# A change to a kernel

A Trainium2 kernel in Tile for eight cores. Each change is traced through the code before it is run; then its result is given, and at the end why.

## The inputs

From the reference program:

~~~python
D_MODEL = 2048
BATCH = 1
SEQ = 512
DEPTH = 2
CHUNK = 64
N_MEM = 256
N_A_LAYERS = DEPTH // 2
N_B_LAYERS = DEPTH - N_A_LAYERS
D_RNN = 3 * D_MODEL // 4
RNN_BLOCK = 128
N_RNN_BLOCKS = D_RNN // RNN_BLOCK
CONV_WIDTH = 4
LRU_C = 8.0
SB_HEAD_DIM = 128
D_SB = 3 * D_MODEL // 4
N_SB_HEADS = D_SB // SB_HEAD_DIM
N_MEM_HEADS = 4
MEM_HEAD_DIM = 128
D_MEM = N_MEM_HEADS * MEM_HEAD_DIM
D_MIX = D_RNN + D_MEM
Q_BLOCK = 128
EPS = 1e-6
kernel_name = "yoco_rglru_stickbreaking_memory_trunk"
_drawn_inputs = setup_float32
def setup_float32(seed: int = 0) -> dict:
    key = jax.random.key(0)
    ks = jax.random.split(key, 24)
    f32 = jnp.float32
    def normal(k, shape, scale):
        return jax.random.normal(k, shape, f32) * scale
    def gain(k, shape):
        return 1.0 + 0.02 * jax.random.normal(k, shape, f32)
    a_pow = jax.random.uniform(ks[13], (N_A_LAYERS, D_RNN), f32, 0.9, 0.999)
    s = a_pow ** (1.0 / LRU_C)
    lru_lambda = jnp.log(s) - jnp.log1p(-s)
    return {
        "x": normal(ks[0], (BATCH, SEQ, D_MODEL), 1.0),
        "mem": normal(ks[1], (BATCH, N_MEM, D_MODEL), 1.0),
        "mem_norm": gain(ks[2], (D_MODEL,)),
        "w_mem_kv": normal(ks[3], (DEPTH, D_MODEL, 2 * D_MEM), D_MODEL ** -0.5),
        "norm_a": gain(ks[4], (N_A_LAYERS, D_MODEL)),
        "w_in_a": normal(ks[5], (N_A_LAYERS, D_MODEL, 2 * D_RNN + 2 * D_MEM), D_MODEL ** -0.5),
        "conv_w": normal(ks[6], (N_A_LAYERS, CONV_WIDTH, D_RNN), CONV_WIDTH ** -0.5),
        "conv_b": normal(ks[7], (N_A_LAYERS, D_RNN), 0.01),
        "w_rec_gate": normal(ks[8], (N_A_LAYERS, N_RNN_BLOCKS, RNN_BLOCK, RNN_BLOCK), RNN_BLOCK ** -0.5),
        "b_rec_gate": normal(ks[9], (N_A_LAYERS, D_RNN), 0.01),
        "w_in_gate": normal(ks[10], (N_A_LAYERS, N_RNN_BLOCKS, RNN_BLOCK, RNN_BLOCK), RNN_BLOCK ** -0.5),
        "b_in_gate": normal(ks[11], (N_A_LAYERS, D_RNN), 0.01),
        "lru_lambda": lru_lambda,
        "w_out_a": normal(ks[12], (N_A_LAYERS, D_MIX, D_MODEL), D_MIX ** -0.5),
        "kv_norm": gain(ks[14], (D_MODEL,)),
        "w_kv": normal(ks[15], (D_MODEL, 2 * D_SB), D_MODEL ** -0.5),
        "norm_b": gain(ks[16], (N_B_LAYERS, D_MODEL)),
        "w_in_b": normal(ks[17], (N_B_LAYERS, D_MODEL, 2 * D_SB + 2 * D_MEM), D_MODEL ** -0.5),
        "w_out_b": normal(ks[18], (N_B_LAYERS, D_SB + D_MEM, D_MODEL), (D_SB + D_MEM) ** -0.5),
        "final_norm": gain(ks[19], (D_MODEL,)),
    }
def setup_float32(seed=0):
    import zlib
    import numpy as np
    out = dict(_drawn_inputs(seed))
    spreads = {}
    factors = {'mem_norm': 8.0,
     'norm_a': 6.601,
     'b_rec_gate': 8.0,
     'b_in_gate': 8.0,
     'kv_norm': 8.0,
     'norm_b': 8.0,
     'final_norm': 2.916}
    for name, (base, spread) in spreads.items():
        noise = np.random.default_rng([zlib.crc32(name.encode()), seed]).standard_normal(out[name].shape)
        drawn = base * np.exp(spread * noise) if base else spread * noise
        out[name] = __import__('jax').numpy.asarray(drawn.astype(out[name].dtype))
    for name, factor in factors.items():
        out[name] = (out[name] * factor).astype(out[name].dtype)
    return out
def setup_inputs():
    return {k: jnp.asarray(v).astype(jnp.bfloat16) for k, v in setup_float32(0).items()}
~~~

## The kernel

This version passes the check below. Lines that stand in the diff are not repeated here, as marked.

~~~python
import ml_dtypes
import numpy as np
import concourse.bass as bass
import concourse.tile as tile
from concourse import mybir
BF = mybir.dt.bfloat16
F32 = mybir.dt.float32
H = mybir.dt.float16
ALU = mybir.AluOpType
AF = mybir.ActivationFunctionType
AX = mybir.AxisListType
D = 2048
EPS = 1e-6
SCALE = 128 ** -0.5
ALL8 = ("core_a", "core_b", "hbm")
CH = [(0, 256), (256, 256)]
GRP = [[0, 1], [2], [3]]
def input_shard_spec():
    return {
        "w_mem_kv": ("core_a", None, ("core_b", "hbm")),
        "w_out_a": (None, None, ALL8),
        "w_out_b": (None, None, ALL8),
        "final_norm": (ALL8,),
    }
def kernel(tc, ins, outs):
    nc = tc.nc
    with (
        tc.sbuf_pool(name="per", bufs=1) as per,
        tc.sbuf_pool(name="wk", bufs=2) as wk,
        tc.psum_pool(name="ps", bufs=2) as ps,
    ):
        E = mybir.EngineType
        with tc.manual_schedule(engines={E.PE, E.Activation, E.DVE, E.Pool, E.SP}):
            body(tc, nc, ins, outs[0], per, wk, ps)
def run(g):
    for _ in g:
        pass
class Weaver:
    def __init__(self):
        self.bgs = []
    def spawn(self, g):
        self.bgs.append([g, 0])
    def step(self, b):
        if callable(b[1]):
            assert b[1]()
            b[1] = 0
        n = next(b[0], None)
        if n is None:
            self.bgs.remove(b)
            return False
        b[1] = n if callable(n) else b[1] + n
        return True
    def tick(self, w):
        for b in list(self.bgs):
            if callable(b[1]):
                if not b[1]():
                    continue
                b[1] = 0
            b[1] -= w
            while not callable(b[1]) and b[1] <= 0 and self.step(b):
                pass
    def join(self, g):
        for b in list(self.bgs):
            if b[0] is g:
                while self.step(b):
                    pass
    def main(self, g):
        for w in g:
            self.tick(w)
def hook(g, n, fn):
    for i, w in enumerate(g):
        yield w
        if i + 1 == n:
            fn()
def body(tc, nc, ins, out, per, wk, ps):
    V, S, G, PE = nc.vector, nc.scalar, nc.gpsimd, nc.tensor
    def P(shape, dt, name):
        return per.tile(shape, dt, name=name)
    def acc(name):
        return ps.tile([128, 2, 256], F32, name=name, tag="acc", bufs=2)
    def misc(shape, dt, name):
        return ps.tile(shape, dt, name=name, tag="misc", bufs=2)
    def obank(name):
        return ps.tile([128, 2, 128], F32, name=name, tag="oo", bufs=2)
    def tp(shape, name, dt=H):
        return ps.tile(shape, dt, name=name, tag="tp", bufs=2)
    pid = nc.sync.partition_id()
    hi = pid // 6
    off_x = nc.sync.snap(pid * 256 + hi * 1536)
    off_g = nc.sync.snap(pid * 256 + hi * 512 + 1536)
    off_k = nc.sync.snap(pid % 6 * 256)
    off_v = nc.sync.snap(off_k + 1536)
# ... lines 93 to 99 stand in the diff
    cbt = nc.inline_tensor(np.concatenate([eye, later], axis=1).astype(ml_dtypes.bfloat16), "cbt")
    sel = np.zeros((8, 128, 4), np.float32)
    for r in range(8):
        rec = 1.0 if r < 6 else 0.0
        sel[r, :, 0] = -rec / 16.0
        sel[r, :, 1] = (1.0 - rec) * 0.5
        sel[r, :, 2] = rec * -0.5
    selt = nc.inline_tensor(sel.reshape(1024, 4), "selt")
    consts = P([128, 256], BF, "consts")
    S.dma_start(out=consts[:], in_=cbt[:, :])
    ident, nmask = consts[:, 0:128], consts[:, 128:256]
    selc = P([128, 4], F32, "selc")
    def nat(name):
        return wk.tile([128, D], BF, name=name, tag="nat", bufs=4)
    def W(name):
        return P([128, 16, 256], BF, name)
    def kview(ap):
        return ap.rearrange("(k p) n -> p k n", p=128)
    last = []
    def load(dst, src):
        i = nc.sync.dma_start(out=dst, in_=src)
        if len(last) >= 4:
            tc.add_manual_dep(i.ins, last[-4].ins.name,
                              mybir.DependencyInfo(mybir.DependencyClass.Sync, mybir.DependencyReason.DATA),
                              reason="keep the DMA queues short")
        last.append(i)
    def load_w(w, view, step=4):
        for k in range(0, 16, step):
            load(w[:, k:k + step, :], view[:, k:k + step, :])
    def load_t(t, view):
        for j in range(2):
            load(t[:, 1024 * j:1024 * j + 1024], view[:, 1024 * j:1024 * j + 1024])
    xf, mf = ins["x"][0], ins["mem"][0]
    wmk = wk.tile([128, 16, 256], BF, name="wmk", tag="wmk", bufs=1)
    wax, wag, woa = W("wax"), W("wag"), W("woa")
    raw = {n: W(n) for n in ("wkk", "wkv", "wbq", "wbg")}
    wkk, wkv, wbq, wbg = (raw[n][:].bitcast(H) for n in ("wkk", "wkv", "wbq", "wbg"))
    xo = P([128, 4, 256], BF, "xo")
    wri = P([128, 2, 2, 128], BF, "wri")
    fg = P([128, 256], BF, "fg")
    pt = P([128, 128], BF, "pt")
    ptb = P([16, 128], BF, "ptb")
    V.memset(pt[:], 0.0)
# ... lines 143 to 148 stand in the diff
    for n in ["conv_b", "b_rec_gate", "b_in_gate", "lru_lambda"]:
        S.dma_start(out=ptb[row:row + 2, :],
                    in_=ins[n][0, bass.ds(off_ks, 256)].rearrange("(u p) -> u p", u=2))
        row += 2
    mt = [nat(f"mt{i}") for i in range(2)]
# ... lines 154 to 159 stand in the diff
    load(mt[1][:, 1024:2048], mf[128:256, 1024:2048])
    load_w(wmk, wmv)
    for i in range(2):
        load_t(xt[i], xf[128 * i:128 * i + 128, :])
    load_w(wax, wia[:, :, bass.ds(off_x, 256)])
    nc.sync.dma_start(out=selc[:], in_=selt[bass.ds(off_s, 128), :])
    nc.sync.dma_start(out=wri[:, 0], in_=ins["w_rec_gate"][0, bass.ds(off_b, 2)].rearrange("u p n -> p u n"))
    nc.sync.dma_start(out=wri[:, 1], in_=ins["w_in_gate"][0, bass.ds(off_b, 2)].rearrange("u p n -> p u n"))
    load_w(wag, wia[:, :, bass.ds(off_g, 256)])
    for i in range(2, 4):
        xt.append(nat(f"xt{i}"))
        load_t(xt[i], xf[128 * i:128 * i + 128, :])
    kvv = kview(ins["w_kv"][:, :])
    wib = kview(ins["w_in_b"][0])
    load_w(raw["wkk"], kvv[:, :, bass.ds(off_k, 256)])
    load_w(woa, kview(ins["w_out_a"][0]))
    load(xo[:], xf[:, bass.ds(off_d, 256)].rearrange("(a p) n -> p a n", p=128))
    load_w(raw["wbq"], wib[:, :, bass.ds(off_x, 256)])
    load_w(raw["wkv"], kvv[:, :, bass.ds(off_v, 256)])
    load_w(raw["wbg"], wib[:, :, bass.ds(off_g, 256)])
    load(fg[:], ins["final_norm"][:].partition_broadcast(128))
    identh = P([128, 128], H, "identh")
    ident32 = P([128, 128], F32, "ident32")
    ones32 = P([128, 128], F32, "ones32")
    ones1 = P([128, 1], BF, "ones1")
    mhalf = P([128, 2], F32, "mhalf")
    V.memset(ones32[:], 1.0)
    V.memset(ones1[:], 1.0)
    V.memset(mhalf[:], -0.5)
# ... lines 189 to 198 stand in the diff
    c1, c2 = P([128, 2], F32, "c1"), P([128, 2], F32, "c2")
    cdg = P([128, 8, 128], BF, "cdg")
    def lru_params():
        t = tp([128, 16], "prm_ps2", BF)
        PE.transpose(t[:], ptb[:], ident[0:16, 0:16])
        V.tensor_copy(out=prm[:, 64:80], in_=t[:])
        S.activation(la1[:], lam, AF.Abs)
        S.activation(la2[:], la1[:], AF.Exp, scale=-1.0)
        S.activation(la1[:], la2[:], AF.Ln, bias=1.0)
        V.tensor_scalar(hb[:], prm[:, BR:BR + 4], 0.5, None, op0=ALU.mult)
        V.tensor_scalar(sp[:], lam, -1.0, 0.0, op0=ALU.mult, op1=ALU.max)
        for i in range(8):
            V.tensor_scalar(cdg[:, i, :], ident, prm[:, CW + i:CW + i + 1], None, op0=ALU.mult)
        V.tensor_add(sp[:], sp[:], la1[:])
        V.tensor_scalar(c1[:], sp[:], -8.0, None, op0=ALU.mult)
        V.tensor_scalar(c2[:], sp[:], -4.0, None, op0=ALU.mult)
# ... lines 215 to 221 stand in the diff
        return f[:, w * g:w * g + w].rearrange("p (r n) -> p r n", r=8)
    ydst = [yall[0][:], half(yall[1], 0), half(yall[1], 1)]
    fdst = [hall[0][:], half(hall[1], 0), half(hall[1], 1)]
    def split(dst, src):
        d = dst.rearrange("p (t s) -> p t s", s=2)
        V.tensor_scalar(d[:, :, 0], src, 1.0 / D, None, op0=ALU.mult)
        V.scalar_tensor_tensor(d[:, :, 1], src, 1.0 / D, d[:, :, 0], op0=ALU.mult, op1=ALU.subtract)
    def rstd_of(ssq, n, name, scale=1.0):
        ms = wk.tile([128, 2], F32, name=f"ms_{name}", tag="ms")
        rs = P([128, 2], F32, f"rs_{name}")
        V.tensor_scalar(ms[:, 0:n], ssq, scale, EPS, op0=ALU.mult, op1=ALU.add)
        G.tensor_tensor(rs[:, 0:n], ms[:, 0:n], mhalf[:, 0:n], op=ALU.pow)
        return rs
    def rows(rs, nt, name):
        dg = wk.tile([128, 2, 128], F32, name=f"dg{name}", tag="sq")
        rp = misc([128, 256], F32, f"rp{name}")
        for t in range(nt):
            V.tensor_scalar(dg[:, t, :], ident32[:], rs[:, t:t + 1], None, op0=ALU.mult)
            PE.matmul(rp[:, 128 * t:128 * t + 128], lhsT=ones32[:], rhs=dg[:, t, :], start=True, stop=True)
# ... lines 241 to 259 stand in the diff
                                 tiles[i][:, 128 * (k0 + k):128 * (k0 + k) + 128], ident)
                yield 1
            for k in range(4):
                gcol = prm[:, gain + k0 + k:gain + k0 + k + 1]
                if k0 % 8:
                    S.activation(dst[:, k0 + k, :], t[:, k, :], AF.Copy, scale=gcol)
                else:
                    V.tensor_scalar(dst[:, k0 + k, :], t[:, k, :], gcol, None, op0=ALU.mult)
    def proj(a, w, src, n):
        for u in range(2):
            for k in range(16):
# ... lines 271 to 316 stand in the diff
            s = free.pop(0)
# ... lines 318 to 344 stand in the diff
        vms = P([128, 2, 2, 2, 128], H, "vms")
        def mem_values(layer):
            t = tp([128, 2, 2, 128], f"vt{layer}")
            for u in range(2):
                for m in range(2):
                    PE.transpose(t[:, u, m, :],
                                 kvall[:, bass.ds(par + 4 * layer + 2, 1), 256 * u + 128 * m:256 * u + 128 * m + 128]
                                 .rearrange("p a n -> p (a n)"), identh)
            V.tensor_scalar(vms[:, layer], t[:], selc[:, 1:2], None, op0=ALU.mult)
        xh = P([128, 2, 3 + 512], H, "xh")
        V.memset(xh[:, :, 0:3], 0.0)
        hprev = [None, None]
        ctx = [dict() for _ in CH]
# ... lines 358 to 368 stand in the diff
            ag = acc(f"ag{c}")
# ... lines 370 to 387 stand in the diff
                gt = misc([128, 2, 256], F32, f"gt{c}{u}")
                for q in range(2):
# ... lines 390 to 396 stand in the diff
            for u in range(2):
                S.activation(aa[:, u, :], tr[:, 0, u, :], AF.Exp, bias=c2[:, u:u + 1], scale=c2[:, u:u + 1])
# ... lines 399 to 432 stand in the diff
        def out_a(c):
            t0, n = CH[c]
            nt = n // 128
            ah = acc(f"ah{c}")
            for j in range(2):
                for t in range(nt):
                    PE.matmul(ah[:, j, 128 * t:128 * t + 128], lhsT=xo[:, t0 // 128 + t, 128 * j:128 * j + 128],
                              rhs=ident, start=(t == 0), stop=False)
                for k in range(16):
                    r, u = k // 2, k % 2
                    PE.matmul(ah[:, j, :], lhsT=woa[:, k, 128 * j:128 * j + 128],
                              rhs=yall[c][:, r, n * u:n * u + n], start=False, stop=(k == 15))
                    yield 1
            hm = P([128, 2 * n + 2 * nt], H, f"hm{c}")
            sq = wk.tile([128, 2, 256], BF, name=f"sq{c}", tag="sq")
            S.activation(sq[:], ah[:], AF.Square)
            V.tensor_copy(out=hm[:, 0:2 * n], in_=ah[:].rearrange("p u n -> p (u n)"))
            pss = misc([128, 2], F32, f"pss{c}")
            for t in range(nt):
                for j in range(2):
                    PE.matmul(pss[:, t:t + 1], lhsT=sq[:, j, 128 * t:128 * t + 128], rhs=ones1[:],
                              start=(j == 0), stop=(j == 1))
            split(hm[:, 2 * n:], pss[:, 0:nt])
            ctx[c]["got_h"] = gather(hall[c][:], hm[:])
            hms.append(hm)
        kT = P([128, 2, 512], H, "kT")
        vv = [P([128, 256], H, f"vv{j}") for j in range(4)]
        def fold(n, w, col, eng, ks=range(16)):
            for k in ks:
                eng.tensor_scalar(w[:, k, :], raw[n][:, k, :], prm[:, col + k:col + k + 1], None, op0=ALU.mult)
        def hk(c):
            n = CH[c][1]
            return lambda k: hall[c][:, k // 2, n * (k % 2):n * (k % 2) + n]
        def b_rows(c):
            n = CH[c][1]
            d = ctx[c]
            ss = wk.tile([128, 2], F32, name=f"ss{c}", tag="ss")
            V.tensor_reduce(ss[:], hall[c][:, :, 2 * n:].rearrange("p r (t s) -> p t r s", s=2), axis=AX.XY, op=ALU.add)
            rs = rstd_of(ss[:], 2, f"b{c}")
            d["R"] = rows(rs, 2, f"b{c}")
            vsc = wk.tile([128, 2], F32, name=f"vsc{c}", tag="vsc")
            V.tensor_scalar(vsc[:], rs[:], selc[:, 2:3], None, op0=ALU.mult)
            d["vsc"] = vsc
        def b_k(c):
            t0, n = CH[c]
            d = ctx[c]
            ak = acc(f"ak{c}")
            yield from hook(proj(ak, wkk, hk(c), n), 20, lambda: b_rows(c))
            for u in range(2):
                V.tensor_mul(kT[:, u, t0:t0 + n], ak[:, u, :], d["R"][:])
        def b_q(c):
            t0, n = CH[c]
            d = ctx[c]
            qT = d["qT"] = wk.tile([128, 2, 256], H, name=f"qT{c}", tag="qT")
            aq = acc(f"aq{c}")
            yield from proj(aq, wbq, hk(c), n)
            for u in range(2):
                V.tensor_mul(qT[:, u, :], aq[:, u, :], d["R"][:])
        def b_v(c):
            t0, n = CH[c]
            d = ctx[c]
            av = acc(f"av{c}")
            for t in range(n // 128):
                for k in range(16):
                    PE.matmul(av[:, t, :], lhsT=hk(c)(k)[:, 128 * t:128 * t + 128], rhs=wkv[:, k, :],
                              start=(k == 0), stop=(k == 15))
                    yield 1
                S.activation(vv[t0 // 128 + t][:], av[:, t, :], AF.Copy, scale=d["vsc"][:, t:t + 1])
            d["v"] = True
        def b_g(c):
            t0, n = CH[c]
            d = ctx[c]
            ag = acc(f"bg{c}")
            yield from proj(ag, wbg, hk(c), n)
            gr = wk.tile([128, 2, 256], F32, name=f"gr{c}", tag="gr")
            for u in range(2):
                V.tensor_mul(gr[:, u, :], ag[:, u, :], d["R"][:])
            tg = wk.tile([128, 2, 256], F32, name=f"tgb{c}", tag="tg")
            S.activation(tg[:], gr[:], AF.Tanh, scale=0.5)
            V.scalar_tensor_tensor(gr[:], tg[:], 1.0, gr[:], op0=ALU.add, op1=ALU.mult)
            d["gr"] = gr
        def stick_z(c, t, u):
            d = ctx[c]
            i = CH[c][0] // 128 + t
            nk = 128 * (i + 1)
            z = misc([128, 512], F32, f"z{c}{u}{t}")
            PE.matmul(z[:, 0:nk], lhsT=d["qT"][:, u, 128 * t:128 * t + 128], rhs=kT[:, u, 0:nk], start=True, stop=False)
            PE.matmul(z[:, nk - 128:nk], lhsT=ident, rhs=nmask, start=False, stop=True)
            kp = wk.tile([128, 512], F32, name=f"kp{c}{u}{t}", tag="a2")
            S.activation(kp[:, 0:nk], z[:, 0:nk], AF.Sigmoid, scale=-SCALE)
            return kp
        def stick_w(c, t, u, kp):
            i = CH[c][0] // 128 + t
            nk = 128 * (i + 1)
            sc = wk.tile([128, 513], F32, name=f"sc{c}{u}{t}", tag="th")
            V.memset(sc[:, nk:nk + 1], 1.0)
            V.tensor_tensor_scan(sc[:, nk - 1::-1], kp[:, nk - 1::-1], kp[:, nk - 1::-1], 1.0,
                                 op0=ALU.mult, op1=ALU.min)
            wq = wk.tile([128, 512], H, name=f"wq{c}{u}{t}", tag="sq")
            V.scalar_tensor_tensor(wq[:, 0:nk], kp[:, 0:nk], 1.0, sc[:, 1:nk + 1], op0=ALU.subtract, op1=ALU.mult)
            return wq
        def stick_t(c, t, u, wq):
            i = CH[c][0] // 128 + t
            wt = tp([128, 4, 128], f"wt{c}{u}{t}")
            for j in range(i + 1):
                PE.transpose(wt[:, j, :], wq[:, 128 * j:128 * j + 128], identh)
            ws = wk.tile([128, 4, 128], H, name=f"ws{c}{u}{t}", tag="xc")
            S.activation(ws[:, 0:i + 1, :], wt[:, 0:i + 1, :], AF.Copy)
            return ws
        def stick_pv(c, t, u, ws, pTs):
            d = ctx[c]
            i = CH[c][0] // 128 + t
            if u == 0:
                d[f"oo{t}"] = obank(f"oo{c}{t}")
            oo = d[f"oo{t}"]
            for m in range(2):
                PE.matmul(oo[:, u, :], lhsT=vms[:, 1, u, m, :], rhs=pTs[u][:, m, 128 * t:128 * t + 128],
                          start=(m == 0), stop=False)
            for j in range(i + 1):
                PE.matmul(oo[:, u, :], lhsT=vv[j][:, 128 * u:128 * u + 128], rhs=ws[:, j, :],
                          start=False, stop=(j == i))
        sent = []
        def send_y(c, t, yy, off, last_t):
            d = ctx[c]
            if c == 1:
                yy, off = wk.tile([128, 2, 128], H, name=f"yb{t + 2}", tag="yyt"), 0
            V.tensor_mul(yy[:, :, off:off + 128], d[f"oo{t}"][:], d["gr"][:, :, 128 * t:128 * t + 128])
            if last_t:
# ... lines 561 to 570 stand in the diff
            for i, (t, u) in enumerate(items):
                if i + 1 < 4:
                    kp[i + 1] = stick_z(c, *items[i + 1])
                wq = stick_w(c, t, u, kp[i])
                yield 8 + 2 * c
                if i == 3:
                    yield lambda: d["gr"] is not d["gra"]
                    send_y(c, 0, yy, 0, c == 1)
                ws = stick_t(c, t, u, wq)
                yield 4
                if i == 0:
                    yield lambda: "v" in d
                stick_pv(c, t, u, ws, pTs)
            send_y(c, 1, yy, 128, True)
        def out_b(g):
            sent[g]()
            ts = GRP[g]
            nt = len(ts)
            n = 128 * nt
            src = ydst[g]
            ab = acc(f"ab{g}")
            fm = P([128, 258 * nt], H, f"fm{g}")
            sf = wk.tile([128, 2], F32, name=f"sfl{g}", tag="l")
            for a, t in enumerate(ts):
                c = t // 2
                off = 128 * (t % 2)
                for j in range(2):
                    PE.matmul(ab[:, a, 128 * j:128 * j + 128], lhsT=hms[c][:, 256 * j + off:256 * j + off + 128],
                              rhs=ident, start=(j == 0), stop=False)
                for k in range(16):
                    r, u = k // 2, k % 2
                    PE.matmul(ab[:, a, :], lhsT=src[:, r, n * u + 128 * a:n * u + 128 * a + 128], rhs=wob[:, k, :],
                              start=False, stop=(k == 15))
                    yield 1
                sq = wk.tile([128, 256], BF, name=f"sqf{g}{t}", tag="sqf")
                S.activation(sq[:], ab[:, a, :], AF.Square, accum_out=sf[:, a:a + 1])
                V.tensor_mul(fm[:, 256 * a:256 * a + 256], ab[:, a, :], fg[:])
            split(fm[:, 256 * nt:], sf[:, 0:nt])
            ctx[0][f"got_f{g}"] = gather(fdst[g], fm[:])
        def final(g):
            ctx[0][f"got_f{g}"]()
            ts = GRP[g]
            nt = len(ts)
            hc = fdst[g]
            ss = wk.tile([128, 2], F32, name=f"sf{g}", tag="ss")
            V.tensor_reduce(ss[:, 0:nt], hc[:, :, 256 * nt:].rearrange("p r (t s) -> p t r s", s=2), axis=AX.XY, op=ALU.add)
            rs = rstd_of(ss[:, 0:nt], nt, f"f{g}")
            for a, t in enumerate(ts):
                ot = wk.tile([128, 8, 256], BF, name=f"ot{t}", tag="nat", bufs=4)
                for e in range(2):
                    o, i = ot[:, 4 * e:4 * e + 4, :], hc[:, 4 * e:4 * e + 4, 256 * a:256 * a + 256]
                    if e:
                        S.activation(o, i, AF.Copy, scale=rs[:, a:a + 1])
                    else:
                        V.tensor_scalar(o, i, rs[:, a:a + 1], None, op0=ALU.mult)
                    nc.sync.dma_start(out=out[0, 128 * t:128 * t + 128, 1024 * e:1024 * e + 1024],
                                      in_=o.rearrange("p r n -> p (r n)"))
# ... lines 628 to 670 stand in the diff
        W_.main(b_q(1))
        W_.join(B0)
        W_.spawn(B1)
        W_.main(b_v(1))
        W_.main(out_b(0))
        W_.main(b_g(1))
        W_.join(B1)
        final(0)
        for g in range(1, 3):
            run(out_b(g))
        for g in range(1, 3):
            final(g)
~~~

## The check

Each version is built for the chip and then run in the instruction-level simulator with its race detector on. The run must end, and the outputs must be finite and agree with the reference within bounds. A version can fail by a data race, a semaphore race, a deadlock, NaN or inf, wrong values, a read of memory that it has not written, or a refusal by the build. The simulator fills memory that was never written with NaN and refuses most reads of bytes that still belong to an earlier tile. Tile gives a tile its slot at its first write; tiles of one tag take their slots in the order in which the code first writes them, while other ready work may be reordered; a deadlock over slots is found when the kernel is built. The race detector takes semaphore waits and drains, with what follows from them, as order. Queue order serves between TensorE's matmuls and transposes, except in the row-tile case below; on another engine it does not order a compute instruction's write after an earlier compute instruction's read, whatever the distance. It also counts as data races, when nothing orders them, two engines on one PSUM bank and 32-partition quadrant, reads included; two matmuls from different row tiles of one tiling mode into one bank and quadrant; and two Pool instructions in which different Q7 cores both read or both write the same 16 partitions, the cores being counted from each operand's start partition. A wait on an engine's compute instruction covers its earlier compute instructions. Most reads of SBUF or PSUM bytes last written under another tensor's name are refused, padding included.

## Change 1, to the kernel above

~~~diff
--- before.py
+++ after.py
@@ -93,7 +93,6 @@
     off_b = nc.sync.snap(pid % 6 * 2)
     off_d = nc.sync.snap(pid * 256)
     off_s = nc.sync.snap(pid * 128)
-    off_ks = S.snap(S.partition_id() % 6 * 256)
     par = PE.snap(PE.partition_id() % 2)
     eye = np.eye(128, dtype=np.float32)
     later = np.where(np.arange(128)[None, :] >= np.arange(128)[:, None], -1e20, 0.0)
@@ -143,6 +142,7 @@
     for i, n in enumerate(["norm_a", "mem_norm", "kv_norm", "norm_b"]):
         v = ins[n][0] if len(ins[n].shape) == 2 else ins[n][:]
         S.dma_start(out=pt[16 * i:16 * i + 16, :], in_=v.rearrange("(k p) -> k p", p=128))
+    off_ks = S.snap(S.partition_id() % 6 * 256)
     for u in range(2):
         S.dma_start(out=ptb[4 * u:4 * u + 4, :], in_=ins["conv_w"][0, :, bass.ds(off_ks + 128 * u, 128)])
     row = 8
@@ -154,6 +154,9 @@
     xt = [nat(f"xt{i}") for i in range(2)]
     wmv = kview(ins["w_mem_kv"][0])
     wia = kview(ins["w_in_a"][0])
+    own = wk.tile([128, D], BF, name="own", tag="tr")
+    load(own[0:64, :], xf[bass.ds(nc.sync.snap(pid * 64), 64), :])
+    load(own[64:96, :], mf[bass.ds(nc.sync.snap(pid * 32), 32), :])
     load(mt[0][:, 0:1024], mf[0:128, 0:1024])
     load(mt[1][:, 0:1024], mf[128:256, 0:1024])
     load(mt[0][:, 1024:2048], mf[0:128, 1024:2048])
@@ -189,10 +192,11 @@
     V.tensor_copy(out=ident32[:], in_=ident)
     V.tensor_copy(out=identh[:], in_=ident)
     GA, GM, GK, GB, CW, CB, BR, LAM = 0, 16, 32, 48, 64, 72, 74, 78
-    prm_ps = tp([128, 64], "prm_ps", BF)
-    PE.transpose(prm_ps[:], pt[0:64, :], ident[0:64, 0:64])
     prm = P([128, 128], F32, "prm")
-    V.tensor_copy(out=prm[:, 0:64], in_=prm_ps[:])
+    def gains():
+        t = tp([128, 64], "prm_ps", BF)
+        PE.transpose(t[:], pt[0:64, :], ident[0:64, 0:64])
+        V.tensor_copy(out=prm[:, 0:64], in_=t[:])
     hb = P([128, 4], F32, "hb")
     lam = prm[:, LAM:LAM + 2]
     la1, la2, sp = P([128, 2], F32, "la1"), P([128, 2], F32, "la2"), P([128, 2], F32, "sp")
@@ -215,7 +219,8 @@
     kvall = P([128, 8, 512], H, "kvall")
     yall = [P([128, 8, 2 * n], H, f"yall{c}") for c, (_, n) in enumerate(CH)]
     hall = [P([128, 8, 2 * n + 2 * (n // 128)], H, f"hall{c}") for c, (_, n) in enumerate(CH)]
-    shared = [kvall] + yall + hall
+    rall = P([128, 8, 96], F32, "rall")
+    shared = [rall, kvall] + yall + hall
     def half(t, g):
         f = t[:].rearrange("p r n -> p (r n)")
         w = t.shape[1] * t.shape[2] // 2
@@ -241,19 +246,9 @@
         R = wk.tile([128, 256], F32, name=f"R{name}", tag="R")
         S.activation(R[:, 0:128 * nt], rp[:, 0:128 * nt], AF.Copy)
         return R
-    def sumsq(tiles, name):
-        ssq = wk.tile([128, 2], F32, name=f"ssq_{name}", tag="ssq")
-        for i in range(2):
-            d0 = wk.tile([128, D], BF, name=f"dump{i}_{name}", tag="tr")
-            if i == 0 or name == "m":
-                S.activation(d0[:], tiles[i][:], AF.Square, accum_out=ssq[:, i:i + 1])
-            else:
-                V.scalar_tensor_tensor(d0[:], tiles[i][:], 1.0, tiles[i][:], op0=ALU.mult, op1=ALU.mult,
-                                       accum_out=ssq[:, i:i + 1])
-        return rstd_of(ssq[:], 2, name, 1.0 / D)
     def transposes(tiles, gain, dst, name):
         for k0 in range(0, 16, 4):
-            t = ps.tile([128, 4, 256], BF, name=f"tp_{name}{k0}", tag="oo" if k0 % 8 else "tp", bufs=2)
+            t = ps.tile([128, 4, 256], BF, name=f"tp_{name}{k0}", tag="oo" if k0 % 8 and name != "x1" else "tp", bufs=2)
             for k in range(4):
                 for i in range(2):
                     PE.transpose(t[:, k, 128 * i:128 * i + 128],
@@ -271,46 +266,40 @@
                 PE.matmul(a[:, u, 0:n], lhsT=w[:, k, 128 * u:128 * u + 128], rhs=src(k),
                           start=(k == 0), stop=(k == 15))
                 yield 1
-    def mem_attend(qs, layer, name, res):
+    def mem_scores(qs, layer, name, tag):
         sc = []
         for u in range(2):
-            s = misc([128, 2, 256], F32, f"ms_{name}{u}")
+            s = ps.tile([128, 2, 256], F32, name=f"ms_{name}{u}", tag=tag, bufs=2)
             for t in range(2):
                 PE.matmul(s[:, t, :], lhsT=qs[u][:, 128 * t:128 * t + 128],
                           rhs=kvall[:, bass.ds(par + 4 * layer, 1), 256 * u:256 * u + 256].rearrange("p a n -> p (a n)"),
                           start=True, stop=True)
-            sc.append(s)
-        yield 4
-        ps_ = []
-        for u in range(2):
             mx = wk.tile([128, 2], F32, name=f"mx_{name}{u}", tag="mx")
-            V.tensor_reduce(mx[:], sc[u][:], axis=AX.X, op=ALU.max)
+            V.tensor_reduce(mx[:], s[:], axis=AX.X, op=ALU.max)
             V.tensor_scalar(mx[:], mx[:], -SCALE, None, op0=ALU.mult)
-            p = wk.tile([128, 2, 256], H, name=f"p_{name}{u}", tag="p")
-            l = wk.tile([128, 2], F32, name=f"l_{name}{u}", tag="l")
-            for t in range(2):
-                S.activation(p[:, t, :], sc[u][:, t, :], AF.Exp, bias=mx[:, t:t + 1], scale=SCALE,
-                             accum_out=l[:, t:t + 1])
-            ps_.append((p, l))
-        yield 12
-        for u in range(2):
-            p, l = ps_[u]
-            V.reciprocal(l[:], l[:])
-            for t in range(2):
-                V.tensor_scalar(p[:, t, :], p[:, t, :], l[:, t:t + 1], None, op0=ALU.mult)
-        yield 6
-        for u in range(2):
-            p, l = ps_[u]
-            pT = tp([128, 2, 256], f"pT_{name}{u}")
-            for t in range(2):
-                for m in range(2):
-                    PE.transpose(pT[:, m, 128 * t:128 * t + 128], p[:, t, 128 * m:128 * m + 128], identh)
-            pTs = wk.tile([128, 2, 256], H, name=f"pTs_{name}{u}", tag="pTs")
-            V.tensor_copy(out=pTs[:], in_=pT[:])
-            res.append(pTs)
-        yield 8
+            sc.append((s, mx))
+        return sc
+    def mem_exp(smx, name):
+        s, mx = smx
+        p = wk.tile([128, 2, 256], H, name=f"p_{name}", tag="p")
+        l = wk.tile([128, 2], F32, name=f"l_{name}", tag="l")
+        for t in range(2):
+            S.activation(p[:, t, :], s[:, t, :], AF.Exp, bias=mx[:, t:t + 1], scale=SCALE, accum_out=l[:, t:t + 1])
+        return p, l
+    def mem_norm(p, l):
+        V.reciprocal(l[:], l[:])
+        for t in range(2):
+            V.tensor_scalar(p[:, t, :], p[:, t, :], l[:, t:t + 1], None, op0=ALU.mult)
+    def mem_flip(p, name):
+        pT = tp([128, 2, 256], f"pT_{name}")
+        for t in range(2):
+            for m in range(2):
+                PE.transpose(pT[:, m, 128 * t:128 * t + 128], p[:, t, 128 * m:128 * m + 128], identh)
+        pTs = wk.tile([128, 2, 256], H, name=f"pTs_{name}", tag="pTs")
+        V.tensor_copy(out=pTs[:], in_=pT[:])
+        return pTs
     with tc.collective(
-        replica_groups=[list(range(8))], shared_outs=[t[:] for t in shared], sems=5 + 2 * len(GRP)
+        replica_groups=[list(range(8))], shared_outs=[t[:] for t in shared], sems=6 + 2 * len(GRP)
     ) as cc:
         free = list(cc.sems)
         def gather(dst, src):
@@ -318,27 +307,48 @@
             inc = cc.remote_dma_broadcast_einops(dst, src, remote_sem=s, repeat="R p f -> S p R f")
             return lambda: cc.wait_inc(s, inc, acquire=[dst])
         mT = wk.tile([128, 16, 256], H, name="mT", tag="uT")
-        run(transposes(mt, GM, mT, "m"))
+        ssq = P([128, 2], F32, "ssq")
+        dmp = wk.tile([128, D], BF, name="dmp", tag="tr")
+        S.activation(dmp[0:96, 0:1024], own[0:96, 0:1024], AF.Square, accum_out=ssq[0:96, 0:1])
+        V.scalar_tensor_tensor(dmp[0:96, 1024:D], own[0:96, 1024:D], 1.0, own[0:96, 1024:D],
+                               op0=ALU.mult, op1=ALU.mult, accum_out=ssq[0:96, 1:2])
+        ms0, rs0 = P([128, 1], F32, "ms0"), P([128, 1], F32, "rs0")
+        V.tensor_add(ms0[0:96, :], ssq[0:96, 0:1], ssq[0:96, 1:2])
+        V.tensor_scalar(ms0[0:96, :], ms0[0:96, :], 1.0 / D, EPS, op0=ALU.mult, op1=ALU.add)
+        G.tensor_tensor(rs0[0:96, :], ms0[0:96, :], mhalf[0:96, 0:1], op=ALU.pow)
+        dg0 = P([128, 96], F32, "dg0")
+        rp0 = misc([128, 96], F32, "rp0")
+        rown = P([128, 96], F32, "rown")
         uTs = [None, None]
-        Rs = {}
         W_ = Weaver()
         def x_in(c):
             uTs[c] = wk.tile([128, 16, 256], H, name=f"uT{c}", tag="uT")
             yield from transposes(xt[2 * c:2 * c + 2], GA, uTs[c], f"x{c}")
-        def setR(key, tiles):
-            rs = sumsq(tiles, key)
-            Rs[key] = lambda: rows(rs, 2, key)
-        setR("m", mt)
+        trm = transposes(mt, GM, mT, "m")
+        for _ in range(4):
+            next(trm)
+        gains()
+        for _ in range(4):
+            next(trm)
+        V.tensor_scalar(dg0[0:96, :], ident32[0:96, 0:96], rs0[0:96, :], None, op0=ALU.mult)
+        PE.matmul(rp0[:], lhsT=ones32[0:96, :], rhs=dg0[0:96, :], start=True, stop=True)
+        V.tensor_copy(out=rown[:], in_=rp0[:])
+        got_r = gather(rall[:], rown[:])
+        run(trm)
+        lru_params()
         am = acc("am")
-        def late_rm():
-            Rs["m"] = Rs["m"]()
         W_.spawn(x_in0 := x_in(0))
-        W_.main(hook(proj(am, wmk, lambda k: mT[:, k, :], 256), 24, late_rm))
+        W_.main(proj(am, wmk, lambda k: mT[:, k, :], 256))
         W_.join(x_in0)
-        rm = Rs["m"]
+        got_r()
+        def rx(c):
+            return rall[:, 4 * c:4 * c + 4, 0:64]
+        def byrow(t):
+            return t.rearrange("p (a b) -> p a b", b=64)
         kvo = P([128, 512], H, "kvo")
         for u in range(2):
-            V.tensor_mul(kvo[:, 256 * u:256 * u + 256], am[:, u, :], rm[:])
+            V.tensor_mul(kvo[:, 256 * u:256 * u + 256].rearrange("p (a b) -> p a b", b=32),
+                         am[:, u, :].rearrange("p (a b) -> p a b", b=32), rall[:, :, 64:96])
         wob = wk.tile([128, 16, 256], BF, name="wob", tag="wmk", bufs=1)
         load_w(wob, kview(ins["w_out_b"][0]))
         got_kv = gather(kvall[:], kvo[:])
@@ -358,11 +368,9 @@
         def a_x(c):
             t0, n = CH[c]
             ax = acc(f"ax{c}")
-            def late():
-                ctx[c]["R"] = Rs[f"x{c}"]()
-            yield from hook(proj(ax, wax, lambda k: uTs[c][:, k, :], n), 24, late)
-            for u in range(2):
-                V.tensor_mul(xh[:, u, 3 + t0:3 + t0 + n], ax[:, u, :], ctx[c]["R"][:])
+            yield from proj(ax, wax, lambda k: uTs[c][:, k, :], n)
+            for u in range(2):
+                V.tensor_mul(byrow(xh[:, u, 3 + t0:3 + t0 + n]), byrow(ax[:, u, :]), rx(c))
         def a_g(c):
             t0, n = CH[c]
             d = ctx[c]
@@ -370,18 +378,26 @@
             yield from proj(ag, wag, lambda k: uTs[c][:, k, :], n)
             gr = wk.tile([128, 2, 256], F32, name=f"gra{c}", tag="gr")
             for u in range(2):
-                V.tensor_mul(gr[:, u, :], ag[:, u, :], d["R"][:])
+                V.tensor_mul(byrow(gr[:, u, :]), byrow(ag[:, u, :]), rx(c))
             d["gr"] = d["gra"] = gr
         def a_chain(c):
             t0, n = CH[c]
             d = ctx[c]
+            if c == 0:
+                got_kv()
+                yield 6
+                mem_values(0)
+            else:
+                yield 6
             xc = wk.tile([128, 2, 256], H, name=f"xc{c}", tag="xc")
-            for u in range(2):
-                cv = misc([128, 256], F32, f"cv{c}{u}")
+            cv = misc([128, 2, 256], F32, f"cv{c}")
+            for u in range(2):
                 for w in range(4):
-                    PE.matmul(cv[:], lhsT=cdg[:, 4 * u + w, :], rhs=xh[:, u, t0 + w:t0 + w + n],
+                    PE.matmul(cv[:, u, :], lhsT=cdg[:, 4 * u + w, :], rhs=xh[:, u, t0 + w:t0 + w + n],
                               start=(w == 0), stop=(w == 3))
-                V.tensor_scalar(xc[:, u, :], cv[:], prm[:, CB + u:CB + u + 1], None, op0=ALU.add)
+                V.tensor_scalar(xc[:, u, :], cv[:, u, :], prm[:, CB + u:CB + u + 1], None, op0=ALU.add)
+            qs = [xh[:, u, 3 + t0:3 + t0 + n] for u in range(2)]
+            sc = mem_scores(qs, 0, f"a{c}", "oo")
             yield 8
             tr = wk.tile([128, 2, 2, 256], F32, name=f"tr{c}", tag="tr")
             for u in range(2):
@@ -390,7 +406,7 @@
                     PE.matmul(gt[:, q, :], lhsT=wri[:, q, u, :], rhs=xc[:, u, :], start=True, stop=True)
                 for q in range(2):
                     S.activation(tr[:, q, u, :], gt[:, q, :], AF.Tanh, bias=hb[:, 2 * q + u:2 * q + u + 1], scale=0.5)
-            yield 8
+            pl = [mem_exp(sc[u], f"a{c}{u}") for u in range(2)]
             aa = wk.tile([128, 2, 256], F32, name=f"aa{c}", tag="aa")
             a2 = wk.tile([128, 2, 256], F32, name=f"a2{c}", tag="a2")
             th = wk.tile([128, 2, 256], F32, name=f"th{c}", tag="th")
@@ -399,34 +415,32 @@
                 S.activation(th[:, u, :], tr[:, 0, u, :], AF.Tanh, bias=c2[:, u:u + 1], scale=c2[:, u:u + 1])
             ix = tr[:, 1]
             V.scalar_tensor_tensor(ix, tr[:, 1], 1.0, xc[:], op0=ALU.add, op1=ALU.mult)
+            yield 8
+            for u in range(2):
+                mem_norm(*pl[u])
             V.tensor_mul(a2[:], aa[:], aa[:])
             V.scalar_tensor_tensor(a2[:], a2[:], 1.0, th[:], op0=ALU.add, op1=ALU.mult)
-            yield 6
-            if c == 0:
-                got_kv()
-                mem_values(0)
-            pTs = []
-            yield lambda: "gr" in d
-            yield from mem_attend([xh[:, u, 3 + t0:3 + t0 + n] for u in range(2)], 0, f"a{c}", pTs)
+            yield 8
+            pT = [mem_flip(pl[u][0], f"a{c}{u}") for u in range(2)]
+            yield lambda: d.get("gr") is not None
             gr = d["gr"]
             tg = wk.tile([128, 2, 256], F32, name=f"tg{c}", tag="tg")
             S.activation(tg[:], gr[:], AF.Tanh, scale=0.5)
+            S.activation(a2[:], a2[:], AF.Sqrt, scale=selc[:, 0:1])
             V.scalar_tensor_tensor(tg[:], tg[:], 1.0, gr[:], op0=ALU.add, op1=ALU.mult)
-            S.activation(a2[:], a2[:], AF.Sqrt, scale=selc[:, 0:1])
+            yield 4
             V.tensor_mul(ix, ix, a2[:])
-            hh = P([128, 2, 256], F32, f"hh{c}")
+            om = misc([128, 2, 256], F32, f"om{c}")
+            for u in range(2):
+                for m in range(2):
+                    PE.matmul(om[:, u, :], lhsT=vms[:, 0, u, m, :], rhs=pT[u][:, m, :], start=(m == 0), stop=(m == 1))
+            hh = ix
             for u in range(2):
                 init = 0.0 if c == 0 else hprev[u]
                 V.tensor_tensor_scan(hh[:, u, :], aa[:, u, :], tr[:, 1, u, :], init, op0=ALU.mult, op1=ALU.add)
                 hprev[u] = hh[:, u, n - 1:n]
-            yield 4
-            d["yy"] = True
             yy = wk.tile([128, 2, 256], H, name=f"yy{c}", tag="yy")
-            for u in range(2):
-                om = misc([128, 256], F32, f"om{c}{u}")
-                for m in range(2):
-                    PE.matmul(om[:], lhsT=vms[:, 0, u, m, :], rhs=pTs[u][:, m, :], start=(m == 0), stop=(m == 1))
-                V.tensor_add(th[:, u, :], om[:], hh[:, u, :])
+            V.tensor_add(th[:], om[:], hh[:])
             V.tensor_mul(yy[:], th[:], tg[:])
             d["got_y"] = gather(yall[c][:], yy[:].rearrange("p u n -> p (u n)"))
         hms = []
@@ -561,10 +575,17 @@
                 g = len(sent)
                 sent.append(gather(ydst[g], yy[:].rearrange("p u n -> p (u n)")))
         def b_chain(c, wait_v):
-            pTs = []
             d = ctx[c]
             items = [(t, u) for t in range(2) for u in range(2)]
-            yield from mem_attend([d["qT"][:, u, :] for u in range(2)], 1, f"b{c}", pTs)
+            yield 6
+            sc = mem_scores([d["qT"][:, u, :] for u in range(2)], 1, f"b{c}", "misc")
+            pl = [mem_exp(sc[u], f"b{c}{u}") for u in range(2)]
+            yield 14
+            for u in range(2):
+                mem_norm(*pl[u])
+            yield 4
+            pTs = [mem_flip(pl[u][0], f"b{c}{u}") for u in range(2)]
+            yield 2
             kp = {0: stick_z(c, *items[0])}
             yield 4
             yy = wk.tile([128, 2, 256], H, name="yb0", tag="yy") if c == 0 else None
@@ -628,43 +649,46 @@
         def do(fn):
             fn()
             yield 0
-        def folding(n, w, col, eng, ks, step):
-            for k in ks:
-                fold(n, w, col, eng, [k])
+        def folding(n, w, col, step=1, act=0):
+            for k in range(16):
+                if k < act:
+                    S.activation(w[:, k, :], raw[n][:, k, :], AF.Copy, scale=prm[:, col + k:col + k + 1])
+                else:
+                    fold(n, w, col, V, [k])
                 yield step
-        lru_params()
-        setR("x0", xt[0:2])
         W_.main(a_x(0))
         A0, A1 = a_chain(0), a_chain(1)
         W_.spawn(A0)
+        W_.spawn(x_in1 := x_in(1))
         W_.main(a_g(0))
-        W_.main(x_in(1))
-        setR("x1", xt[2:4])
+        W_.join(x_in1)
         W_.main(a_x(1))
         W_.spawn(A1)
-        fK = folding("wkk", wkk, GK, V, range(16), 2)
+        fK = folding("wkk", wkk, GK, 2, 8)
         W_.spawn(fK)
         W_.main(a_g(1))
         W_.join(A0)
         ctx[0]["got_y"]()
-        run(folding("wbq", wbq, GB, G, range(8), 0))
         W_.main(out_a(0))
         W_.join(A1)
         W_.join(fK)
         mem_values(1)
+        fQ = folding("wbq", wbq, GB, 0, 8)
+        run(fQ)
         ctx[0]["got_h"]()
         W_.main(b_k(0))
-        run(folding("wbq", wbq, GB, V, range(8, 16), 0))
         W_.main(b_q(0))
         B0, B1 = b_chain(0, None), b_chain(1, None)
         W_.spawn(B0)
         ctx[1]["got_y"]()
-        fV = folding("wkv", wkv, GK, V, range(16), 2)
+        fV = folding("wkv", wkv, GK, 2, 8)
         W_.spawn(fV)
         W_.main(out_a(1))
         W_.join(fV)
-        run(folding("wbg", wbg, GB, G, range(16), 0))
+        fG = folding("wbg", wbg, GB, 2, 8)
+        W_.spawn(fG)
         W_.main(b_v(0))
+        W_.join(fG)
         W_.main(b_g(0))
         ctx[1]["got_h"]()
         W_.main(b_k(1))
~~~

### Trace

1. The hunks in order.
- `off_ks` moves below the four gain DMAs.
- `own`, tag "tr" [128, 2048] BF, gets 64 rows of x and 32 rows of mem.
- `gains()` wraps the first transpose into `prm`.
- `rall` [128, 8, 96] F32 joins `shared`.
- `sumsq` goes, and the "x1" transposes use only "tp".
- `mem_attend` becomes four functions, `mem_scores` with a tag argument, and sems become 6 + 2*3.
- Prologue: `ssq`, `dmp`, `ms0`, `rs0`, `dg0`, `rp0` (misc), `rown`, one more gather, and `lru_params` earlier.
- `a_x`, `a_g` and kvo multiply by `rall`.
- `a_chain`: `cv` is one bank, scores go to "oo", `om` is one bank, and `hh` aliases `ix`.
- `b_chain` scores use "misc".
- Folding moves from Pool to S and V, and the weave changes.

2. `off_ks`: its first printed use, the `conv_w` load, follows the new line on the same queue. This closes.

3. Is `own` fully written and in bounds? Core 7 reads x rows 448 to 511 and mem rows 224 to 255. Writes cover partitions 0:64 and 64:96, and both reads use `own[0:96, ...]`. S takes columns 0:1024 and V takes 1024:2048, into separate `ssq` columns and separate halves of `dmp`. `ms0`, `rs0` and `dg0` are written and read on 0:96 only. All operands start at partition 0, so the unequal-quadrant hazard does not arise. No NaN enters.

4. The matmul into `rp0` has K = 96 (`ones32[0:96, :]`, `dg0[0:96, :]`) and writes [128, 96] fp32, 384 B of one bank. Column j sums one diagonal, giving rs0[j] on all partitions. `rown` is copied whole before its gather.

5. Indices. `rall[:, r, 0:64]` holds x rows 64r to 64r+63. `rx(1)` is blocks 4 to 7, rows 256 to 511, shape [128, 4, 64], which matches `byrow` of 256 columns. For mem, `rall[:, :, 64:96]` is [128, 8, 32] against `am` split with b=32. The values are (ssq/D + EPS)^-0.5, as the removed `sumsq` gave. Each multiply has one PSUM input, so the two-PSUM-input restriction in the Trainium skill's PSUM page does not bite.

6. Semaphores. Gathers: rall, kvall, yall x2, hall x2 make 6; `sent` x3 and `got_f` x3 make 6. The total of 12 equals 6 + 2*3. Each `free.pop(0)` gives a fresh one, so rall and kvall increments cannot be confused. `got_r()` stands before the kvo multiply, the first reader of `rall`, and acquires it. `rown` is never rewritten. `rall` is in `per`, where no other tile shares its slot, so no earlier tile owned its bytes.

7. Does `prm` exist when read? Four `next(trm)` calls trace the k0=0 transposes and stop at the fourth yield, before evacuation. `gains()` then writes `prm[:, 0:64]`, and the fifth `next` traces evacuation with GM columns. Slots: k0=0 holds one "tp", `prm_ps` the other; k0=4 uses "oo". `lru_params` comes after `run(trm)`, when "tp" is drained, and fills columns 64:80 before `a_chain` uses them.

8. "nat" has four slots: mt0, mt1, xt0, xt1, then xt2 and xt3 wait for mt. The mt readers are now only the `trm` transposes. Between them PE meets `rp0`, which needs `own`; SP loads `own` ahead of mt and of xt2. No cycle.

9. "tr" with two slots: `own`, `dmp`, `tr0`, `tr1`. `own` is last read and `dmp` last written in the prologue. `hh = ix` keeps `tr0` alive through `hprev` until chain 1 scans; `tr1` has the other slot, and no fifth tile follows. The scan's output equals its second input element for element, in one instruction with identical patterns, so no later input is overwritten early.

10. Is `hprev` set before chain 1 uses it? During `a_g(0)`, A0 steps at ticks 1, 6, 14, 22 and 30, then yields the callable on "gr". `gr` is set as `a_g(0)` ends. At tick 1 of `a_x(1)` it passes, yields 4, and finishes by tick 5. A1 is spawned later, so `hprev` is set. A1 reaches its callable about tick 30 of `a_g(1)` and resumes in `out_a(0)`, well before `join(A1)`, so the assertion holds.

11. "tp" while x_in1 is woven with A0: one open x1 tile may hold a slot across yields. `mem_values(0)` and the two `mem_flip` calls each write, then copy out immediately. pT1 waits for the V copy of pT0, which depends on no later transpose. Slots come from those free, so no cycle. Would "oo" be a problem? x1 no longer uses it, so A0's two score tiles own both slots until `mem_exp`; A1's pair and then `obank` follow after release.

12. "misc": `cv`, two `gt` and `om` are each consumed in the step that writes them; so are `pss` and the b_rows `rp`. The b scores take both slots, and `mem_exp` for both is traced in the same step, before the first `stick_z`. No tile stays open across a yield in a way that starves another.

13. Banks. In `cv`, V reads half u=0 and PE then starts half u=1 in the same bank. Both are accesses of one tile, and same-bank pairs of two engines are serialised. The Trainium skill's PSUM page says `first_mm` clears bits over the bank, not data; each u group in `cv` and `om` finishes before the next starts, so no open group is lost. In the scores tile, S needs `mx`, which V derives from its own read, so the two reads are ordered.

14. Does V or S read kvall early? A0 calls `got_kv()` before `mem_values(0)` and `mem_scores`. A1's reads trace later. `vms[:, 0]` is written before `om`.

15. "p", "l", "pTs": A0's pair is finished before A1 starts, A1 is joined before B0, and B0 before B1. `sfl0` shares "l": B1's `mem_norm` falls about tick 21 of `b_v(1)`, before `out_b(0)`. This closes.

16. Folding: k < 8 on S with `AF.Copy` and a [128, 1] fp32 scale, k >= 8 on V, each in place over the same 2-byte elements. fK, fQ, fV and fG each end (join or run) before `b_k(0)`, `b_q(0)`, `b_v(0)` and `b_g(0)`. The removed Pool folds leave no wait behind. `d["yy"]` is dropped with no printed reader.

17. B0's callable on "v": v is set when `b_v(0)` ends, and B0 joins only after `b_q(1)`. B1 waits on `gr` from `b_g(1)` and is joined right after it, so both assertions hold.

18. SBUF: added 3072 + 384 + 384 and three small tiles padded to 32 B, 3936 B. Removed: two `hh` of 2048 B, the old two-slot ssq tag and three `rs_` tiles, 4256 B. Use falls by 320 B.

19. No fault found. The riskiest new access is the read of `hprev` in `tr0` across chains, closed by A0 ending in `a_x(1)` and by `tr1` taking the other slot. Next is the two-slot "tp" weave, closed by the immediate copies. Some risk remains in builder limits on the added registers and on the gather. The forecast is a pass.

Verdict before the run: it passes the check (chance of passing: 82 in 100).

### Result

The version passed the check.

## Why change 1 passed

A near version deadlocked:

~~~text
concourse.bass_interp.DeadlockException: Deadlock detected!
Tile ms_a01_504 (needed by I-505, InstMatmult from kernel.py::274) is waiting for a slot of tag 'oo' of pool 'ps' (bufs=2); all of that tag's slots are held by ms_a00_498, tp_x14_473.
If the tiles on a line above must be live at the same time, raise bufs= for their tag or give some of them another tag.
Core 0, ins I-506, InstMatmult from kernel.py::274 deadlocked waiting for instruction I-505, InstMatmult from kernel.py::274 to start in instruction I-506
Core 0, ins I-508, InstTensorReduce from kernel.py::278 deadlocked waiting for instruction I-505, InstMatmult from kernel.py::274 to complete in instruction I-508
[cut]
~~~

From that version to this one:

~~~diff
--- before.py
+++ after.py
@@ -249,5 +249,5 @@
     def transposes(tiles, gain, dst, name):
         for k0 in range(0, 16, 4):
-            t = ps.tile([128, 4, 256], BF, name=f"tp_{name}{k0}", tag="oo" if k0 % 8 else "tp", bufs=2)
+            t = ps.tile([128, 4, 256], BF, name=f"tp_{name}{k0}", tag="oo" if k0 % 8 and name != "x1" else "tp", bufs=2)
             for k in range(4):
                 for i in range(2):
~~~

The easiest place to break was tag "oo", two slots. A0 puts both score tiles there (`sc = mem_scores(qs, 0, f"a{c}", "oo")`), and `x_in1` is woven with A0, leaving a PSUM tile not yet evacuated at each `yield 1`. The line that keeps it right is `tag="oo" if k0 % 8 and name != "x1" else "tp"`.

The near version lacks that condition. By hand, A0 reaches its scores on tick 6 of `a_g(0)`; `x_in1` has then made six yields, so `tp_x14` (k0 = 4) has k = 0 and 1 of four traced. The message lists the holders `ms_a00_498` and `tp_x14_473`, with `ms_a01_504` waiting at I-505. The rest of `tp_x14` and the `gt` matmuls come later on TensorE. In the code S meets the Tanh on `gt` before `mem_exp`, which frees `ms_a00`. Neither holder can be freed, so the build finds a cycle. The deciding rule, from the message, is that live tiles of a tag may not exceed its bufs.

On "tp" the open x1 tile meets one A0 tile: tick 1 runs only `got_kv()`, and `mem_values(0)` runs on tick 6 while `tp_x14` is open. `vt0` takes the slot that `tp_x10` left when it was evacuated, and V copies it out in the same step, so `tp_x18` can follow. The flips come on tick 30, after `x_in1` ended on tick 16. Before the change the scores used "misc".

The trace in hindsight. Step 11 decided it: "x1 no longer uses it, so A0's two score tiles own both slots until `mem_exp`" is the line the near version's deadlock tests. The step's "Slots come from those free, so no cycle" is brief; the tick count gives the firmer reason. Its "pT1 waits for the V copy of pT0" does not hold in this weave: `x_in1` has ended before the flips, so each flip has a slot of its own; nothing rests on it.

Step 15's "about tick 21" recounts to tick 20 (1, 6, then 14 more), still inside the 32 ticks of `b_v(1)`; its conclusion stands. Recounted and confirmed: step 6's 12 semaphores, step 10's ticks 1, 6, 14, 22 and 30, and step 18's 3936 B against 4256 B. Step 9's "no fifth tile" holds: tag "tr" has `own`, `dmp`, `tr0` and `tr1`. The result settles step 19's doubt about builder limits for this build; behaviour on a chip is not run.

To carry over. When generators are woven and one holds a PSUM tile across its yields, count by ticks which tiles of each tag are live when another generator first writes that tag, and check that no holder's release is queued behind the waiting write.
